# Denser PE share of the last expert-row sums, and a half-split final normalisation and store for the last token block

A Trainium2 kernel in raw Bass, reviewed for correctness before it was run.

## The reference

~~~python
import jax, jax.numpy as jnp
from jax import lax
import numpy as np
D_MODEL = 1024
BATCH = 1
SEQ = 512
DEPTH = 1
EPS = 1e-6
NEG_INF = -1e30
N_ATTN_HEADS = 8
ATTN_HEAD_DIM = 64
ATTN_V_DIM = 2 * ATTN_HEAD_DIM
QK_WIDTH = N_ATTN_HEADS * 2 * ATTN_HEAD_DIM
ATTN_WIDTH = N_ATTN_HEADS * ATTN_V_DIM
ROT_DIM = ATTN_HEAD_DIM // 4
ROPE_THETA = 500000.0
Q_BLOCK = 128
POOL_WINDOWS = (2, 4, 8, 16)
N_POOL_GROUPS = len(POOL_WINDOWS)
POOL_WIDTH = D_MODEL
POOL_GROUP_DIM = POOL_WIDTH // N_POOL_GROUPS
IN_WIDTH = 2 * QK_WIDTH + ATTN_WIDTH + POOL_WIDTH
N_BRANCHES = 2
N_MOD = 6
PEER_HEADS = 8
N_KEYS = 128
N_EXPERTS = N_KEYS * N_KEYS
PEER_QUERY_DIM = 256
PEER_HALF = PEER_QUERY_DIM // 2
PEER_TOPK = 16
PEER_TOKEN_BLOCK = 128
kernel_name = "hybrid_pool_diffattn_peer_block"
def rms_norm(x, gain):
    xf = x.astype(jnp.float32)
    y = xf * lax.rsqrt(jnp.mean(xf * xf, axis=-1, keepdims=True) + EPS)
    return (y * gain.astype(jnp.float32)).astype(x.dtype)
def rope_partial(t, cos, sin):
    half = ROT_DIM // 2
    c = cos[:, :, None, None, :]
    s = sin[:, :, None, None, :]
    t1 = t[..., :half].astype(jnp.float32)
    t2 = t[..., half:ROT_DIM].astype(jnp.float32)
    rot = jnp.concatenate([t1 * c - t2 * s, t2 * c + t1 * s], axis=-1).astype(t.dtype)
    return jnp.concatenate([rot, t[..., ROT_DIM:]], axis=-1)
def causal_multiscale_pool(xp):
    S = xp.shape[1]
    xf = xp.astype(jnp.float32)
    cs = jnp.cumsum(xf, axis=1)
    t = jnp.arange(S)
    outs = []
    for g, w in enumerate(POOL_WINDOWS):
        csg = cs[:, :, g]
        lag = jnp.pad(csg, ((0, 0), (w, 0), (0, 0)))[:, :S]
        cnt = jnp.minimum(t + 1, w).astype(jnp.float32)[None, :, None]
        outs.append((csg - lag) / cnt - xf[:, :, g])
    return jnp.stack(outs, axis=2).astype(xp.dtype)
def diff_attention(q, k, v, lam):
    S = q.shape[1]
    scale = ATTN_HEAD_DIM ** -0.5
    outs = []
    for i in range(S // Q_BLOCK):
        lo, hi = i * Q_BLOCK, (i + 1) * Q_BLOCK
        qb, kb, vb = q[:, lo:hi], k[:, :hi], v[:, :hi]
        s = jnp.einsum('bqhcd,bkhcd->bhcqk', qb, kb).astype(jnp.float32) * scale
        mask = (lo + jnp.arange(Q_BLOCK))[:, None] >= jnp.arange(hi)[None, :]
        p = jax.nn.softmax(jnp.where(mask, s, NEG_INF), axis=-1)
        a = p[:, :, 0] - lam * p[:, :, 1]
        outs.append(jnp.einsum('bhqk,bkhd->bqhd', a.astype(vb.dtype), vb))
    return jnp.concatenate(outs, axis=1)
def _peer_block(hb, ib, gb, down, up):
    u = down[ib]
    pre = jnp.einsum('td,thkd->thk', hb, u).astype(jnp.float32)
    w = (gb * jax.nn.gelu(pre, approximate=False)).astype(hb.dtype)
    return jnp.einsum('thk,thkd->td', w, up[ib])
def peer(h, w_query, sub_keys, down, up):
    B, S, D = h.shape
    T = B * S
    hf = h.reshape(T, D)
    q = (hf @ w_query).reshape(T, PEER_HEADS, 2, PEER_HALF)
    s = jnp.einsum('thpd,pkd->thpk', q, sub_keys).astype(jnp.float32)
    sv, si = lax.top_k(s, PEER_TOPK)
    cand = (sv[:, :, 0, :, None] + sv[:, :, 1, None, :]).reshape(T, PEER_HEADS, PEER_TOPK * PEER_TOPK)
    cand_idx = (si[:, :, 0, :, None] * N_KEYS + si[:, :, 1, None, :]).reshape(T, PEER_HEADS, PEER_TOPK * PEER_TOPK)
    top_s, top_pos = lax.top_k(cand, PEER_TOPK)
    idx = jnp.take_along_axis(cand_idx, top_pos, axis=-1)
    g = jax.nn.softmax(top_s, axis=-1)
    nb = T // PEER_TOKEN_BLOCK
    out = lax.map(
        lambda a: _peer_block(a[0], a[1], a[2], down, up),
        (hf.reshape(nb, PEER_TOKEN_BLOCK, D),
         idx.reshape(nb, PEER_TOKEN_BLOCK, PEER_HEADS, PEER_TOPK),
         g.reshape(nb, PEER_TOKEN_BLOCK, PEER_HEADS, PEER_TOPK)))
    return out.reshape(B, S, D)
def setup_inputs(seed: int = 0) -> dict:
    key = jax.random.key(seed)
    ks = jax.random.split(key, 26)
    f32 = jnp.float32
    D, L = D_MODEL, DEPTH
    def nrm(k, shape, scale):
        return jax.random.normal(k, shape, f32) * scale
    return {
        'x': nrm(ks[0], (BATCH, SEQ, D), 1.0),
        'c': nrm(ks[1], (BATCH, D), 1.0),
        'positions': jax.random.randint(ks[2], (BATCH, 1), 0, 4096, jnp.int32) + jnp.arange(SEQ, dtype=jnp.int32)[None, :],
        'norm_mix_gain': 1.0 + nrm(ks[3], (L, D), 0.05),
        'norm_ffn_gain': 1.0 + nrm(ks[4], (L, D), 0.05),
        'w_ada': nrm(ks[5], (L, D, N_MOD * D), D ** -0.5),
        'b_ada': nrm(ks[6], (L, N_MOD * D), 0.02),
        'w_in': nrm(ks[7], (L, D, IN_WIDTH), D ** -0.5),
        'w_gate': nrm(ks[8], (L, D, N_BRANCHES * D), D ** -0.5),
        'b_gate': nrm(ks[9], (L, N_BRANCHES * D), 0.02),
        'pool_w': nrm(ks[10], (L, N_POOL_GROUPS, POOL_GROUP_DIM, POOL_GROUP_DIM), POOL_GROUP_DIM ** -0.5),
        'pool_scale': 1.0 + nrm(ks[11], (L, POOL_WIDTH), 0.1),
        'lambda_q1': nrm(ks[12], (L, ATTN_HEAD_DIM), 0.1),
        'lambda_k1': nrm(ks[13], (L, ATTN_HEAD_DIM), 0.1),
        'lambda_q2': nrm(ks[14], (L, ATTN_HEAD_DIM), 0.1),
        'lambda_k2': nrm(ks[15], (L, ATTN_HEAD_DIM), 0.1),
        'attn_subln_gain': 1.0 + nrm(ks[16], (L, ATTN_WIDTH), 0.05),
        'w_branch_pool': nrm(ks[17], (L, POOL_WIDTH, D), POOL_WIDTH ** -0.5),
        'w_branch_attn': nrm(ks[18], (L, ATTN_WIDTH, D), ATTN_WIDTH ** -0.5),
        'w_out': nrm(ks[19], (L, D, D), D ** -0.5),
        'peer_w_query': nrm(ks[20], (L, D, PEER_HEADS * PEER_QUERY_DIM), D ** -0.5),
        'peer_sub_keys': nrm(ks[21], (L, 2, N_KEYS, PEER_HALF), PEER_HALF ** -0.5),
        'peer_down': nrm(ks[22], (L, N_EXPERTS, D), D ** -0.5),
        'peer_up': nrm(ks[23], (L, N_EXPERTS, D), 0.3),
        'final_norm_gain': 1.0 + nrm(ks[24], (D,), 0.05),
    }
def reference(x, c, positions, norm_mix_gain, norm_ffn_gain, w_ada, b_ada, w_in, w_gate, b_gate,
              pool_w, pool_scale, lambda_q1, lambda_k1, lambda_q2, lambda_k2, attn_subln_gain,
              w_branch_pool, w_branch_attn, w_out, peer_w_query, peer_sub_keys, peer_down, peer_up,
              final_norm_gain):
    B, S, D = x.shape
    inv_freq = ROPE_THETA ** (-jnp.arange(0, ROT_DIM, 2, dtype=jnp.float32) / ROT_DIM)
    ang = positions.astype(jnp.float32)[..., None] * inv_freq
    cos, sin = jnp.cos(ang), jnp.sin(ang)
    c_act = jax.nn.silu(c)
    for l in range(DEPTH):
        mod = (c_act @ w_ada[l] + b_ada[l]).reshape(B, N_MOD, D)
        shift_m, scale_m, gate_m, shift_f, scale_f, gate_f = [mod[:, i, None, :] for i in range(N_MOD)]
        h = rms_norm(x, norm_mix_gain[l]) * (1.0 + scale_m) + shift_m
        proj = h @ w_in[l]
        q, k, v, xp = jnp.split(proj, [QK_WIDTH, 2 * QK_WIDTH, 2 * QK_WIDTH + ATTN_WIDTH], axis=-1)
        pooled = causal_multiscale_pool(xp.reshape(B, S, N_POOL_GROUPS, POOL_GROUP_DIM))
        ya = jnp.einsum('bsgc,gcd->bsgd', pooled, pool_w[l]).reshape(B, S, POOL_WIDTH) * pool_scale[l]
        y_pool = ya @ w_branch_pool[l]
        lam_init = 0.8 - 0.6 * float(np.exp(-0.3 * l))
        lam = (jnp.exp(jnp.sum(lambda_q1[l] * lambda_k1[l]).astype(jnp.float32))
               - jnp.exp(jnp.sum(lambda_q2[l] * lambda_k2[l]).astype(jnp.float32)) + lam_init)
        qh = rope_partial(q.reshape(B, S, N_ATTN_HEADS, 2, ATTN_HEAD_DIM), cos, sin)
        kh = rope_partial(k.reshape(B, S, N_ATTN_HEADS, 2, ATTN_HEAD_DIM), cos, sin)
        vh = v.reshape(B, S, N_ATTN_HEADS, ATTN_V_DIM)
        o = diff_attention(qh, kh, vh, lam)
        o = rms_norm(o, attn_subln_gain[l].reshape(N_ATTN_HEADS, ATTN_V_DIM)) * (1.0 - lam_init)
        y_attn = o.reshape(B, S, ATTN_WIDTH) @ w_branch_attn[l]
        gates = jax.nn.sigmoid(h @ w_gate[l] + b_gate[l]).reshape(B, S, N_BRANCHES, D)
        merged = gates[:, :, 0] * y_pool + gates[:, :, 1] * y_attn
        x = x + gate_m * (merged @ w_out[l])
        h2 = rms_norm(x, norm_ffn_gain[l]) * (1.0 + scale_f) + shift_f
        x = x + gate_f * peer(h2, peer_w_query[l], peer_sub_keys[l], peer_down[l], peer_up[l])
    return rms_norm(x, final_norm_gain)
_drawn_inputs = setup_inputs
def setup_inputs(seed=0):
    import zlib
    import numpy as np
    out = dict(_drawn_inputs(seed))
    spreads = {}
    factors = {'b_gate': 8.0,
     'lambda_q1': 3.389,
     'lambda_q2': 8.0,
     'lambda_k2': 3.013,
     'attn_subln_gain': 3.405,
     'norm_ffn_gain': 3.048}
    for name, (base, spread) in spreads.items():
        noise = np.random.default_rng([zlib.crc32(name.encode()), seed]).standard_normal(out[name].shape)
        drawn = base * np.exp(spread * noise) if base else spread * noise
        out[name] = __import__('jax').numpy.asarray(drawn.astype(out[name].dtype))
    for name, factor in factors.items():
        out[name] = (out[name] * factor).astype(out[name].dtype)
    return out
~~~

## The kernel before

This version passed the check below.

Parts that the change does not touch are left out, as marked.

~~~python
import concourse.bass as bass
from concourse import mybir
from contextlib import ExitStack
import itertools
import numpy as np
P = 128
D = 1024
S = 512
KT = D // P
TB = S // P
CH = 256
HEADS = 8
HD = 64
ROT = 16
WINDOWS = (2, 4, 8, 16)
PADW = 16
NKEYS = 128
PH = 8
TOPK = 16
EPS = 1e-6
LAM_INIT = 0.8 - 0.6 * float(np.exp(-0.3 * 0))
GB = 2
DB = TB - GB
DT = DB * P
ET = 128
RING = 4
URING = 9
EARLY_SLOTS = (0, 1, 2, 3, 8, 9, 10)
STEP_SLOTS = (0, 1, 2, 3, 8)
SPARE = 11
SPARE_LAG = 6
SUM_STEPS = ()
EARLY_SUMS = len(SUM_STEPS)
PAIRS = 72
EXP_AT = 58
PICK_AT = 61
WIDEN_AT = (34, 42)
FIRST_CREDIT = -7.0
DOTS_EXP = 3
SPREAD_AT = 64
STEP_DOTS = 2
MORE_DOTS = 4
DOTS_PICK = 9
EARLY_DOTS = 112
LATE_DOTS = 256
POOLED = 8
GELU_AT = 100
WIDEN_ROWS_AT = 80
ROUTE_PER_DOT = 0.95
HALF = {"queryA": 0, "queryB": 1}
HT = S // 2
SUM_PE = tuple(range(219, 244, 3)) + tuple(range(245, 252, 2))
SUM_JOIN = 253
DIAG_LEAD = 4
Y_AT = {150: 0, 222: 2, 229: 3}
SQUARE_AT = {150: 0, 222: 2, 229: 3}
SCALE_AT = {160: 0, 227: 2, 234: 3}
OUT_ORDER = (0, 2, 3, 1)
NEG = -3.0e38
MASKED = -1.0e30
MAGIC = 12582912.0
TWO_PI = (6.28125, 0.0019350051879882812, 3.0199157663446332e-07)
PI_BELOW = 3.1415925
C_ID, C_MASK, C_FREQ, C_INV, C_IOTA = 0, 128, 256, 257, 273
C_W = 273 + 128
K_C, K_BADA, K_BGATE, K_PSCALE, K_GMIX, K_GFFN, K_SUBLN = 0, 8, 56, 72, 80, 88, 96
K_W = 104
STAGES = (("xp", 4), ("gateA", 4), ("pool", 1), ("branchP", 4), ("q", 4), ("k", 4), ("v", 4),
          ("gateB", 4), ("branchA", 4), ("out", 4), ("queryA", 8), ("queryB", 8))
def chunk_plan():
    plan = []
    for s, n in STAGES:
        if s == "q":
            plan += [(t, c) for c in range(4) for t in ("q", "k", "v")]
        elif s not in ("k", "v"):
            plan += [(s, c) for c in range(n)]
    return plan
CHUNKS = chunk_plan()
FIRST = {s: CHUNKS.index((s, 0)) for s, _ in STAGES}
ADA_LATE = {("xp", 1): 1, ("xp", 2): 1, ("xp", 3): 1, ("branchP", 0): 1, ("branchP", 1): 1, ("branchP", 2): 1,
# ... lines 81 to 90 left out
STREAM = stream_plan()
AT = {item: n for n, item in enumerate(STREAM)}
RAW_SLOTS = 3
OUTSIDE = 8
ADA_BANK = (7, 5, 7, 7, 7, 7)
ADA_BEFORE_X = 1
POOL_CHUNKS = [FIRST["queryA"] + c for c in range(POOLED) if c != 1]
POOL_ITEMS = [AT["w", n] for n in POOL_CHUNKS]
WOVEN = FIRST["q"]
WOVEN_END = FIRST["branchA"]
SLOTS = range(-12, 4 * (WOVEN_END - WOVEN) - 12)
PAIR_SLOTS = ((0, 1, 3, 4, 6, 7, 9, 10), (0, 1, 3, 4, 6, 7, 9, 10), (0, 1, 3, 4, 6, 7, 9, 10),
              (0, 1, 2, 3, 4, 5, 6, 7))
UNITS = [(h, qb) for h in range(HEADS) for qb in range(TB)]
UNIT_AT = {12 * c + s: 8 * c + n for c in range(4) for n, s in enumerate(PAIR_SLOTS[c])}
TURN_AT = {12 * (c - 1) + s: 4 * c + r for c in range(4) for r, s in enumerate((5, 7, 10, 13))}
POST_AT = 47
TR_AFTER, PV_AFTER = 2, 3
def slot_of(g):
    return WOVEN + (g + 12) // 4, (g + 12) % 4
QUAD_STEP = [SPREAD_AT + q * (ET - SPREAD_AT) // (DT // 4) for q in range(DT // 4)]
# ... lines 112 to 127 left out
ROWS = row_plan()
def summed(g):
    if g in SUM_PE:
        return "pe", SUM_PE.index(g) + 1
    return "dve", g + 1 - sum(1 for m in SUM_PE if m <= g)
def score_before(s, c):
    return (8 * HALF[s] + c - 1,)
X1_AT = {("queryA", 0): (0, 2), ("queryA", 1): (4, 6), ("queryA", 2): (1, 3), ("queryA", 3): (5, 7)}
OUT_HALVES = ((6, 0), (7, 0), (6, 1), (7, 1))
# ... lines 137 to 159 left out
TILES = tile_plan()
TILE_AT = {(k, i): n for n, (k, i, _) in enumerate(TILES)}
# ... lines 162 to 169 left out
BANK, BEFORE = bank_plan()
# ... lines 171 to 174 left out
def layer(nc, consts, chans, rows, xT_d, pos_d, subk_d, ada_d, wdram, downT, down, up, x1d, gated, out):
    f32, f32r = mybir.dt.float32, mybir.dt.float32r
    i32, u32, bf16 = mybir.dt.int32, mybir.dt.uint32, mybir.dt.bfloat16
    ALU, ACT, AX = mybir.AluOpType, mybir.ActivationFunctionType, mybir.AxisListType
    with ExitStack() as ctx:
        def sem(name):
            return ctx.enter_context(nc.semaphore(name))
        region = ctx.enter_context(nc.sbuf_tensor("region_base", [P, 1], f32))
        base = 64
        taken = [0]
        def place(name, shape, dt, kb):
            lead = int(kb * 1024) - base
            with ExitStack() as tmp:
                if lead > 0:
                    tmp.enter_context(nc.sbuf_tensor(name + "_lead", [P, lead // 4], f32))
                t = tmp.enter_context(nc.sbuf_tensor(name, shape, dt))
            return t
        low = [0.25]
        def small(name, shape, dt=f32):
            words = int(np.prod(shape[1:]))
            t = place(name, shape, dt, low[0])
# ... lines 196 to 236 left out
        kT = place("kT", [P, 4, S], f32, 108)
        v_t = place("v_t", [P, 2, TB, CH], f32, 116)
        comb = place("comb", [P, 2, S], f32, 124)
        combT = place("combT", [P, 2, S], f32, 128)
# ... lines 241 to 256 left out
        xpT = place("xpT", [P, KT, PADW + S], f32, 164)
        o_tok = place("o_tok", [P, TB, D], f32, 164)
        xR = place("xR", [P, KT, S], f32, 164)
        sq2 = place("sq2", [P, 2, S], f32, 164)
# ... lines 261 to 282 left out
        start_f = scratch("start_f", [P, 2, PH, TOPK])
        rowij = scratch("rowij", [P, 2, P])
        top_h = scratch("top_h", [P, 2, PH, 2, TOPK], bf16)
        best_h = scratch("best_h", [P, PH, 2, TOPK], bf16)
        iota_h = scratch("iota_h", [P, TOPK, TOPK], bf16)
        top_x = [place(f"top_x{n}", [P, PH * 2, TOPK, TOPK], bf16, kb) for n, kb in enumerate((92, 76))]
        hot = place("hot", [P, PH * 2, TOPK, TOPK], bf16, 84)
        h2row = place("h2row", [P, GB, D], f32, 140)
        stream = place("stream", [P, RING, D], f32, 164)
        ring = [place(f"ring{n}", [P, D], f32, kb)
                for n, kb in enumerate((180, 184, 188, 192, 148, 152, 156, 160, rope_at, 132, 136, 140))]
        bias_row = place("bias_row", [P, D], f32, 197)
        at = [196.0]
        picked = scratch("picked", [P, DB, 3, P], f32, 199)
        ijT = scratch("ijT", [P, DB, 2, P], f32, 201)
        gT = scratch("gT", [P, DB, P], f32, 202)
        gneg = scratch("gneg", [P, DB, P], f32, 203)
        accum = place("accum", [P, GB, D], f32, 196)
        at = [204.0]
        pre = scratch("pre", [P, GB, P], f32, 207)
        idx = scratch("idx", [P, GB, P], i32, 207)
        share = scratch("share", [P, GB, P], f32, 207)
        expsum = small("expsum", [P, TB, PH])
        fin_ss = small("fin_ss", [P, 3, TB])
        one_row = small("one_row", [P, P])
        x1stage = place("x1stage", [P, TB, D], f32, 180)
        x1tok = place("x1tok", [P, TB, D], f32, 12)
        yrow = place("yrow", [P, TB, D], f32, 28)
        gate_fin = place("gate_fin", [P, D], f32, 44)
        gain_row = place("gain_row", [P, D], f32, 48)
        junk = place("junk", [P, D], f32, 52)
        bank = ctx.enter_context(nc.psum_tensor("bank", [P, 8, S], f32))
        const_in = sem("const_in")
        chan_in = sem("chan_in")
        ada_in = [sem(f"ada_in{n}") for n in range(OUTSIDE)]
        lo_half = sem("lo_half")
        pos_in = sem("pos_in")
        xT_in = sem("xT_in")
        xR_in = sem("xR_in")
        row_in = sem("row_in")
        raw_in = [sem(f"raw_in{n}") for n in range(RAW_SLOTS)]
        raw_free = sem("raw_free")
        hi_ready = sem("hi_ready")
        lo_ready = sem("lo_ready")
        tile_ready = sem("tile_ready")
        act_emptied = sem("act_emptied")
        dve_emptied = sem("dve_emptied")
        cact_ready = sem("cact_ready")
        ones_ready = sem("ones_ready")
# ... lines 332 to 373 left out
        idx_ready = sem("idx_ready")
        pick_ready = sem("pick_ready")
        pickT_ready = sem("pickT_ready")
        pickTs_ready = sem("pickTs_ready")
        stream_in = [sem(f"stream_in{n}") for n in range(RING)]
        tile_used = sem("tile_used")
        ge_ready = sem("ge_ready")
        oh_ready = sem("oh_ready")
        ohw_ready = sem("ohw_ready")
        gel_used = sem("gel_used")
        weighed = sem("weighed")
        gcopied = sem("gcopied")
        gmm = sem("gmm")
        w_ready = sem("w_ready")
        ring_in = [sem(f"ring_in{n}") for n in range(len(ring))]
        dot_done = sem("dot_done")
        pre_ready = sem("pre_ready")
        gel_ready = sem("gel_ready")
        sum_done = sem("sum_done")
        pe_summed = sem("pe_summed")
        diag_ready = sem("diag_ready")
        share_ready = sem("share_ready")
        psum_done = sem("psum_done")
        fin_in = sem("fin_in")
        rows_wide = sem("rows_wide")
        rows_ready = sem("rows_ready")
        y_ready = sem("y_ready")
        ss_ready = sem("ss_ready")
        out_ready = sem("out_ready")
        out_stored = sem("out_stored")
        block = ctx.enter_context(nc.Block())
        def wait_emptied(eng, kind, index):
            who, n = emptied(kind, index)
            eng.wait_ge(act_emptied if who == "act" else dve_emptied, n)
        def raw_arrived(eng, n):
            m = n - OUTSIDE
            if m < 0:
                eng.wait_ge(ada_in[n], 16)
            else:
                eng.wait_ge(raw_in[m % RAW_SLOTS], 16 * (m // RAW_SLOTS + 1))
        def raw_at(n):
            return ada_raw[n][:, :] if n < OUTSIDE else raw[:, (n - OUTSIDE) % RAW_SLOTS, :]
        def raw_w(n):
            return raw_at(AT["w", n]).rearrange("p (k n) -> p k n", k=KT)
        N_OP = dict(norm1=0, pooled=8, ya=16, o=24, merged=32, norm2=40)
        QUERY = FIRST["queryA"]
        QUERY_B = FIRST["queryB"]
        N_MEAN = dict(norm1=0, norm2=1)
        row_slot, row_round, row_prior = {}, {}, {}
        def place_rows():
# ... lines 424 to 426 left out
            for t, row in enumerate(ROWS):
# ... lines 428 to 435 left out
                row_slot[row], row_round[row] = slot, used[slot]
                row_prior[row] = ROWS[last_use[slot]] if last_use[slot] >= 0 else None
                last_use[slot] = t
        def row_arrived(eng, kind, g):
# ... lines 440 to 442 left out
        def w_done(eng, n):
            stage, c = CHUNKS[n]
            last = {"pool": 7, "v": c * TB + TB - 1}.get(stage, 2 * c + 1 + 2 * ((stage, c) == ("out", 3)))
            eng.wait_ge(tile_ready, TILE_AT[stage, last] + 1)
        @block.sync
        def _(sp):
            sp.dma_start(chan[:, :], chans).then_inc(chan_in, 16)
            for n, item in enumerate(STREAM):
# ... lines 451 to 474 left out
                    wait_emptied(sp, "gaterow", 1)
                    sp.dma_start(gated, bias_row[0:1, :]).then_inc(gate_stored, 16)
                if item == ("w", QUERY + 5):
                    wait_emptied(sp, "x1tok", 7)
                    sp.dma_start(x1d, x1stage[:, :, :]).then_inc(x1_stored, 16)
                if item == ("w", FIRST["branchA"] + 1):
                    sp.wait_ge(ahi_ready, N_OP["o"] + 8)
                    sp.dma_start(xR[:, :, :], xT_d).then_inc(xR_in, 16)
            sp.wait_ge(part_ready, 24 + 2 * KT)
            for n in range(2 * ET):
                if n >= RING:
                    sp.wait_ge(tile_used, n - RING + 1)
                src = downT[n] if n < ET else up[(n - ET) * P:(n - ET + 1) * P, :]
                sp.dma_start(stream[:, n % RING, :], src).then_inc(stream_in[n % RING], 16)
                if n == 2:
                    wait_emptied(sp, "score", 15)
                if n == ET + 64:
                    sp.wait_ge(x1_stored, 16)
                    sp.wait_ge(gate_stored, 16)
                    sp.dma_start(x1tok[:, :, :], x1d).then_inc(fin_in, 16)
                    sp.dma_start(gate_fin[0:1, :], gated).then_inc(fin_in, 16)
                    sp.dma_start(gain_row[0:1, :], rows[0:1, 0:D]).then_inc(fin_in, 16)
            for tb in range(TB):
                sp.wait_ge(out_ready, tb + 1)
                sp.dma_start(out[OUT_ORDER[tb]], yrow[:, OUT_ORDER[tb], :]).then_inc(out_stored, 16)
            sp.wait_ge(out_stored, 16 * TB)
        @block.tensor
        def _(pe):
            def mm3(dst, lhi, llo, rhi, rlo, first, last):
                pe.matmul(dst, lhi, rhi, start=first, stop=False)
                pe.matmul(dst, lhi, rlo, start=False, stop=False)
                return pe.matmul(dst, llo, rhi, start=False, stop=last)
            def free_bank(t):
                if BEFORE[t] is not None:
                    wait_emptied(pe, *TILES[BEFORE[t]][:2])
            def mean(rhs, b=6):
                for k in range(len(rhs)):
                    last = pe.matmul(bank[:, b, :], ones[:, :], rhs[k], start=(k == 0),
                                     stop=(k == len(rhs) - 1))
                last.then_inc(mean_ready, 1)
            def ada_columns(j, units=0):
                pe.wait_ge(ada_acc, j + 1)
                if j >= 2:
                    pe.wait_ge(ada_done, j)
                if units:
                    pe.wait_ge(o_ready, units)
                for m in range(KT):
                    last = pe.matmul(bank[:, ADA_BANK[j], 3 * P + m:3 * P + m + 1], acc_ada[:, j % 2, m * P:(m + 1) * P],
                                     ones[:, 0:1], start=True, stop=True)
                last.then_inc(ada_col, 1)
# ... lines 525 to 571 left out
            def o_columns(h):
# ... lines 573 to 575 left out
                if h >= 2:
                    pe.wait_ge(alo_ready, N_OP["o"] + h - 1)
                for tb in range(TB):
                    last = pe.transpose(bank[:, 6 + h % 2, tb * P:(tb + 1) * P],
                                        o_tok[:, tb, h * P:(h + 1) * P], ident)
# ... lines 581 to 811 left out
        def _(act):
            def whi_make(n):
# ... lines 814 to 816 left out
                if n >= 2:
                    w_done(act, n - 2)
                act.activation(whi[:, n % 2], raw_w(n), ACT.Copy).then_inc(hi_ready, 1)
            def tile(kind, i):
                t = TILE_AT[kind, i]
                act.wait_ge(tile_ready, t + 1)
                return bank[:, BANK[t], :]
            def root(n, scale):
                act.wait_ge(mean_ready, n + 1)
                act.activation(rms1[:, :], bank[:, 6, :], ACT.Sqrt, bias=eps_t[:, :], scale=scale)\
                   .then_inc(root_ready, 1)
            def norm2_root(half):
                act.wait_ge(mean_ready, N_MEAN["norm2"] + half + 1)
                act.wait_ge(root_used, 1)
                act.activation(rms1[:, half * HT:(half + 1) * HT], bank[:, 6 + half, 0:HT], ACT.Sqrt,
                               bias=eps_t[:, :], scale=1.0 / D).then_inc(root_ready, 1)
            act.wait_ge(chan_in, 16)
            act.activation(cact[:, :], chan[:, K_C:K_C + KT], ACT.Silu).then_inc(cact_ready, 1)
            act.wait_ge(xT_in, 16)
            for k in range(KT):
                act.activation(sq1[:, k, :], xT[:, k, :], ACT.Square).then_inc(sq_ready, 1)
            act.wait_ge(ones_ready, 1)
            root(0, 1.0 / D)
# ... lines 840 to 851 left out
            def pooled_high(i):
                act.wait_ge(part_ready, 8 + i + 1)
                act.activation(r1_hi[:, i, :], pool_y[:, i % 2, :], ACT.Copy).then_inc(ahi_ready, 1)
            def exps(u):
                n, par = (UNITS[u][1] + 1) * P, u % 2
# ... lines 857 to 859 left out
                for x in range(2):
                    act.activation(prob[:, par, x, 0:n], bank[:, 2 + 2 * par + x, 0:n], ACT.Exp,
                                   bias=att_bias[:, par, x:x + 1], scale=HD ** -0.5,
                                   accum_out=att_sum[:, u, x:x + 1]).then_inc(prob_ready, 1)
            def turned(u):
                n = (UNITS[u][1] + 1) * P
                act.wait_ge(tr_ready, u + 1)
                if u >= 2:
                    act.wait_ge(pv_ready, u - 1)
                act.activation(combT[:, u % 2, 0:n], bank[:, 6, 0:n], ACT.Copy).then_inc(trs_ready, 1)
            def o_out(u):
                h, qb = UNITS[u]
                src = bank[:, 7, 0:P]
                act.wait_ge(pv_ready, u + 1)
                act.activation(o_junk[:, :], src, ACT.Square, accum_out=o_sum[:, u:u + 1])
                act.activation(o_tok[:, qb, h * P:(h + 1) * P], src, ACT.Copy).then_inc(o_ready, 1)
            def o_scale(h):
                if h == 0:
# ... lines 878 to 883 left out
            def o_high(h):
                act.wait_ge(oT_ready, h + 1)
                act.activation(r1_hi[:, h, :], bank[:, 6 + h % 2, :], ACT.Identity, bias=0.0,
                               scale=gain_o[:, h:h + 1]).then_inc(ahi_ready, 1)
            def woven_tile(stage, i):
                if stage == "gateB":
                    if i == 6:
                        act.wait_ge(rot_used, 16)
                    act.activation(sigB[:, i, :], tile(stage, i), ACT.Identity,
                                   bias=chan[:, K_BGATE + KT + i:K_BGATE + KT + i + 1]).then_inc(act_emptied, 1)
                elif stage == "v":
                    c, tb = i // TB, i % TB
                    src = tile(stage, i)
                    if c >= 2 and tb == 0:
                        act.wait_ge(pv_ready, 8 * (c - 1))
                    act.activation(v_t[:, c % 2, tb, :], src[:, 0:CH], ACT.Copy).then_inc(act_emptied, 1)
                else:
                    c, m = i // 2, i % 2
                    n = 4 * c + m + (2 if stage == "k" else 0)
                    src = tile(stage, i)
                    if n >= 2:
                        act.wait_ge(rot_used, n - 1)
                    act.activation(q_raw[:, n % 2, :], src, ACT.Copy).then_inc(act_emptied, 1)
            def woven(g):
                n, j = slot_of(g)
# ... lines 909 to 924 left out
                if g == POST_AT:
                    act.wait_ge(post_ready, 1)
                    act.activation(o_root[:, :], o_root[:, :], ACT.Sqrt).then_inc(oroot_ready, 1)
                if g > POST_AT:
                    first = 2 * (g - POST_AT - 1)
# ... lines 930 to 946 left out
            def h2_high(half, between={}):
                toks = slice(half * HT, (half + 1) * HT)
                for k in range(KT):
# ... lines 950 to 952 left out
                    act.activation(hT_hi[:, k, toks], h2T[:, k, toks], ACT.Identity,
                                   bias=modc[:, 24 + k:25 + k]).then_inc(ahi_ready, 1)
            def h2_shift(half):
                toks = slice(half * HT, (half + 1) * HT)
                for k in range(KT):
# ... lines 958 to 961 left out
                    act.activation(h2T[:, k, toks], h2T[:, k, toks], ACT.Identity,
                                   bias=modc[:, 24 + k:25 + k]).then_inc(h2_ready, 1)
            def widen(n, part):
                if part == 0:
# ... lines 966 to 970 left out
                act.activation(top_x[n % 2][:, heads], src.unsqueeze(3).broadcast_to([P, PH, TOPK, TOPK]),
                               ACT.Copy).then_inc(top_wide, 1)
            def score_out(u):
                src = tile("score", u)
# ... lines 975 to 978 left out
            for n, (stage, c) in enumerate(CHUNKS):
# ... lines 980 to 998 left out
                elif stage == "gateA":
                    for m in range(2):
# ... lines 1001 to 1003 left out
                        act.activation(mergedP[:, i, :], tile(stage, i), ACT.Sigmoid,
                                       bias=chan[:, K_BGATE + i:K_BGATE + i + 1]).then_inc(act_emptied, 1)
                elif stage == "pool":
                    for i in range(8):
                        src = tile(stage, i)
                        act.activation(ya_hi[:, i, :], src, ACT.Identity, bias=0.0,
                                       scale=chan[:, K_PSCALE + i:K_PSCALE + i + 1]).then_inc(ahi_ready, 1)
                elif stage == "branchA":
                    for m in range(2):
                        i = 2 * c + m
                        act.wait_ge(part_ready, 16 + i + 1)
                        act.activation(hT_hi[:, i, :], tmpo[:, i, :], ACT.Copy).then_inc(ahi_ready, 1)
                elif stage == "out" and c == 3:
                    act.activation(lamt[:, 0:1], eps_t[:, :], ACT.Sqrt)
# ... lines 1018 to 1020 left out
                elif stage in HALF:
# ... lines 1022 to 1030 left out
                    if (stage, c) in (("queryA", 4), ("queryA", 6)):
                        for k in range(c - 4, c - 2):
                            if k == 0:
                                act.wait_ge(part_ready, 24 + 2 * KT)
                            act.activation(h2row[:, k // 2, (k % 2) * S:(k % 2 + 1) * S],
                                           tile("h2tok", k), ACT.Copy).then_inc(act_emptied, 1)
                    for m in range(2):
                        if c >= 2 or stage == "queryB":
# ... lines 1039 to 1055 left out
            def pick_out(b):
                act.wait_ge(pickT_ready, b + 1)
                act.activation(ijT[:, b, 0, :], bank[:, 6 + b, 0:P], ACT.Copy, bias=0.0, scale=-1.0)
                act.activation(ijT[:, b, 1, :], bank[:, 6 + b, P:2 * P], ACT.Copy)
                act.activation(gneg[:, b, :], bank[:, 6 + b, 2 * P:3 * P], ACT.Copy, bias=0.0, scale=-1.0)
                act.activation(gT[:, b, :], bank[:, 6 + b, 2 * P:3 * P], ACT.Copy).then_inc(pickTs_ready, 1)
            def weighted_hots(q):
                par, b, t0 = q % 2, q * 4 // P, q * 4 % P
                if q >= 2:
                    act.wait_ge(gmm, q - 1)
                for n in range(4):
                    act.activation(h2T[:, 4 * par + n, P:2 * P], cst[:, C_IOTA:C_IOTA + P], ACT.Abs,
                                   bias=ijT[:, b, 0, t0 + n:t0 + n + 1])
                act.drain()
                for n in range(4):
                    t = t0 + n
                    last = act.activation(h2T[:, 4 * par + n, P:2 * P], h2T[:, 4 * par + n, P:2 * P], ACT.Relu,
                                          bias=gT[:, b, t:t + 1], scale=gneg[:, b, t:t + 1])
                last.then_inc(ohw_ready, 1)
            def copy_rest(q, i):
                act.wait_ge(weighed, q + 1)
                if i + 1 < ET:
                    act.activation(wmat[:, i + 1:ET, 4 * q:4 * q + 4],
                                   bank[:, 6 + q % 2, :].rearrange("p (t i) -> p i t", t=4)[:, i + 1:ET, :], ACT.Copy)
                act.drain()
                act.sem_inc(gcopied, 1)
            for i in range(ET):
                if i in for_tile:
                    widen(*for_tile[i])
                if i == EXP_AT:
                    act.wait_ge(routes_done, 1)
                    for n in range(TB):
                        exponentials(n)
                if i == PICK_AT + 1:
# ... lines 1090 to 1101 left out
                act.drain()
                act.sem_inc(ge_ready, 1)
                for q in quads_at(i + 1):
                    weighted_hots(q)
                for q in quads_at(i):
                    copy_rest(q, i)
            gelu_dots(1)
            act.wait_ge(rows_wide, 1)
            for n, row in enumerate((gate_fin, gain_row)):
                last = act.activation(row[:, :], bank[:, 4 + 2 * n:6 + 2 * n, :].rearrange("p a b -> p (a b)"), ACT.Copy)
            last.then_inc(rows_ready, 1)
            def square(tb, n):
                act.wait_ge(y_ready, n)
                act.activation(junk[:, :], yrow[:, tb, :], ACT.Square, accum_out=fin_ss[:, 0, tb:tb + 1])
                act.drain()
                act.activation(fin_ss[:, 1, tb:tb + 1], fin_ss[:, 0, tb:tb + 1], ACT.Sqrt, bias=eps_t[:, :],
                               scale=1.0 / D).then_inc(ss_ready, 1)
            act.wait_ge(share_ready, GB)
            for g in range(GB * P):
                if g + DIAG_LEAD in SUM_PE:
                    n = SUM_PE.index(g + DIAG_LEAD)
                    if n >= 2:
                        act.wait_ge(pe_summed, n - 1)
                    act.activation(diag[:, n % 2, :], ident, ACT.Copy, bias=0.0,
                                   scale=share[:, 1, g + DIAG_LEAD - P:g + DIAG_LEAD - P + 1]).then_inc(diag_ready, 1)
                if g in SQUARE_AT:
                    square(SQUARE_AT[g], sorted(SQUARE_AT).index(g) + 1)
            square(1, TB)
        @block.vector
        def _(dve):
            def ada_chunk(j, r):
                n = AT["ada", j, r]
                raw_arrived(dve, n)
                if j >= 2 and r == 0:
                    dve.wait_ge(ada_col, j - 1)
                for k in range(2):
                    ada_add(j, r, k)
            def ada_add(j, r, k):
                n = AT["ada", j, r]
                acc = acc_ada[:, j % 2, :]
                src = raw_at(n)[:, k * D:(k + 1) * D]
                col = cact[:, 2 * r + k:2 * r + k + 1]
                if r == 0 and k == 0:
                    last = dve.tensor_scalar(acc, src, col, None, ALU.mult)
                else:
                    last = dve.scalar_tensor_tensor(acc, src, col, acc, ALU.mult, ALU.add)
                if k and n >= OUTSIDE:
                    last.then_inc(raw_free, 1)
                dve.drain()
                if k and r == 3:
                    dve.sem_inc(ada_acc, 1)
            def ada_first(j, r):
                raw_arrived(dve, AT["ada", j, r])
# ... lines 1155 to 1173 left out
            def wlo_part(n, part):
                ks = slice(part * (KT // 2), (part + 1) * (KT // 2))
                if part == 0:
                    dve.wait_ge(hi_ready, n + 1)
# ... lines 1178 to 1181 left out
            def follow_weights(n):
                if n not in POOL_CHUNKS:
# ... lines 1184 to 1186 left out
                    dve.drain()
                    dve.sem_inc(raw_free, 1)
            def ada_after(n):
                return list(itertools.takewhile(lambda item: item[0] == "ada", STREAM[AT["w", n] + 1:]))
# ... lines 1191 to 1204 left out
            def inverse_root(n, dst=rms1[:, :]):
                dve.wait_ge(root_ready, n + 1)
                dve.reciprocal(dst, dst)
                dve.drain()
            def lo_part(dst, src, hi, count, scalar=None, op=ALU.add):
                dve.wait_ge(ahi_ready, count)
                if scalar is None:
# ... lines 1212 to 1519 left out
            def dots(count, upto=GB * P):
                for g in range(done[0], min(done[0] + count, upto)):
                    b, k = g // P, g % P
                    row = row_arrived(dve, "down", g)
                    dve.tensor_tensor_reduce(out=row[:, :], in0=row[:, :],
                                             in1=h2row[:, b, :], scale=1.0, scalar=0.0, op0=ALU.mult,
                                             op1=ALU.add, accum_out=pre[:, b, k:k + 1]).then_inc(dot_done, 1)
                    done[0] = g + 1
            credit = [FIRST_CREDIT]
# ... lines 1529 to 1680 left out
            def shares(b):
                dve.wait_ge(gel_ready, b + 1)
                dve.tensor_tensor(share[:, b, :], share[:, b, :], pre[:, b, :], ALU.mult)
                dve.drain()
                dve.sem_inc(share_ready, 1)
            assert done[0] == EARLY_DOTS, done
            for q in quads_at(SPREAD_AT):
                one_hots(q)
            for i in range(SPREAD_AT, ET):
# ... lines 1690 to 1694 left out
                if i == ET - 1:
                    dve.drain()
                    dve.sem_inc(w_ready, 1)
                dots(STEP_DOTS + (i % MORE_DOTS == 0))
                if i == GELU_AT - 4:
                    assert done[0] >= P, done
                    dve.drain()
                    dve.sem_inc(pre_ready, 1)
                if i == GELU_AT + 4:
                    shares(0)
            assert done[0] == LATE_DOTS, done
            dots(GB * P)
            dve.drain()
            dve.sem_inc(pre_ready, 1)
            def y_make(tb):
                if tb == 0:
                    dve.wait_ge(fin_in, 48)
                    dve.wait_ge(rows_ready, 1)
                if tb == 2:
                    dve.wait_ge(psum_done, 1)
                src = accum[:, tb, :] if tb < GB else \
                    bank[:, 2 * (tb - GB):2 * (tb - GB) + 2, :].rearrange("p a b -> p (a b)")
                dve.tensor_tensor(yrow[:, tb, :], src, gate_fin[:, :], ALU.mult)
                dve.drain()
                dve.tensor_tensor(yrow[:, tb, :], yrow[:, tb, :], x1tok[:, tb, :], ALU.add)\
                   .then_inc(y_ready, 1)
                dve.drain()
            def scale_out(tb, n):
                dve.wait_ge(ss_ready, n)
                dve.reciprocal(fin_ss[:, 2, tb:tb + 1], fin_ss[:, 1, tb:tb + 1])
                dve.drain()
                dve.scalar_tensor_tensor(yrow[:, tb, :], yrow[:, tb, :], fin_ss[:, 2, tb:tb + 1],
                                         gain_row[:, :], ALU.mult, ALU.mult).then_inc(out_ready, 1)
            for g in range(GB * P):
                b, k = g // P, g % P
                if g in Y_AT:
                    y_make(Y_AT[g])
                if g in SCALE_AT:
                    scale_out(SCALE_AT[g], sorted(SCALE_AT).index(g) + 1)
                if g == SUM_JOIN:
                    dve.wait_ge(pe_summed, len(SUM_PE))
                    dve.tensor_tensor(accum[:, 1, :], bank[:, 4:6, :].rearrange("p a b -> p (a b)"), accum[:, 1, :],
                                      ALU.add)
                    dve.drain()
                if g in SUM_PE:
                    continue
                row = row_arrived(dve, "up", g)
                if k == 0:
                    last = dve.tensor_scalar(accum[:, b, :], row[:, :], share[:, b, k:k + 1], None, ALU.mult)
                else:
                    last = dve.scalar_tensor_tensor(accum[:, b, :], row[:, :], share[:, b, k:k + 1],
                                                    accum[:, b, :], ALU.mult, ALU.add)
                last.then_inc(sum_done, 1)
                if g == P // 2:
                    shares(1)
                dve.drain()
            y_make(1)
            dve.tensor_tensor(x1tok[:, 1, :], yrow[:, 1, :], gain_row[:, :], ALU.mult)
            dve.drain()
            dve.wait_ge(ss_ready, TB)
            dve.reciprocal(fin_ss[:, 2, 1:2], fin_ss[:, 1, 1:2])
            dve.drain()
            dve.tensor_scalar(yrow[:, 1, :], x1tok[:, 1, :], fin_ss[:, 2, 1:2], None, ALU.mult).then_inc(out_ready, 1)
        @block.gpsimd
        def _(pool):
            def gather(table, b, k, slot):
                pool.indirect_dma_start(
                    out=ring[slot][:, :], out_offset=None, in_=table,
                    in_offset=bass.IndirectOffsetOnAxis(ap=idx[:, b, k:k + 1], axis=0))\
                    .then_inc(ring_in[slot], 16)
            def wlo_first():
                pool.wait_ge(hi_ready, 1)
                pool.tensor_tensor(wlo[:, 0, :, 0:P], raw_w(0)[:, :, 0:P], whi[:, 0].bitcast(f32)[:, :, 0:P],
                                   ALU.subtract).then_inc(lo_half, 1)
            def wlo_make(n):
                pool.wait_ge(lo_ready, n)
                pool.wait_ge(hi_ready, n + 1)
                pool.tensor_tensor(wlo[:, n % 2].rearrange("p a b -> p (a b)"),
                                   raw_w(n).rearrange("p a b -> p (a b)"),
                                   whi[:, n % 2].bitcast(f32).rearrange("p a b -> p (a b)"), ALU.subtract)\
                    .then_inc(lo_ready, 1)
                pool.drain()
                pool.sem_inc(qraw_free, 1)
            def partners(n):
                c, r = n // 4, n % 4
                wait_emptied(pool, "q" if r < 2 else "k", 2 * c + r % 2)
                if n >= 2:
# ... lines 1782 to 1793 left out
            for kind, g in ROWS:
# ... lines 1795 to 1798 left out
                if kind == "down" and g == 0:
                    pool.wait_ge(x1_stored, 16)
                if prior is None and RING <= slot < 8:
                    pool.wait_ge(gmm, DT // 4)
                elif prior is not None and prior[0] == "down":
                    pool.wait_ge(dot_done, prior[1] + 1)
                elif prior is not None:
                    who, n = summed(prior[1])
                    pool.wait_ge(pe_summed if who == "pe" else sum_done, n)
                gather(down if kind == "down" else up, b, k, slot)
def constants():
# ... lines 1810 to 1812 left out
    for p in range(P):
        r = p % HD
        if r < ROT:
            c[p, C_FREQ] = inv[r % (ROT // 2)] * (-1.0 if r < ROT // 2 else 1.0)
    c[:, C_MASK:C_MASK + P] = np.where(np.arange(P)[:, None] >= np.arange(P)[None, :], 0.0, MASKED)
    c[:, C_INV:C_INV + 16] = 1.0 / np.arange(1, 17)
    c[:, C_IOTA:C_IOTA + P] = np.arange(P)
    return c
def kernel(**inputs):
# ... lines 1822 to 1855 left out
    t = {k: nc.dram_tensor("in_" + k, v.shape, mybir.dt.from_np(v.dtype), kind="ExternalInput").ap()
         for k, v in arrays.items()}
    gated = nc.dram_tensor("gated", (1, D), mybir.dt.float32, kind="Internal").ap()
    x1d = nc.dram_tensor("x1d", (P, TB, D), mybir.dt.float32, kind="Internal").ap()
    out = nc.dram_tensor("out", (TB, P, D), mybir.dt.float32, kind="ExternalOutput").ap()
# ... lines 1861 to 1866 left out
~~~

## The change

The tail of the kernel is shortened in two ways. The tensor engine now takes every second row from 219 to 251 of the gathered expert sums, 17 rows instead of 13, so the vector engine has fewer rows left to fold in. For token block 1, the residual add is split into two column halves so that the scalar engine can square the first while the second is being added. The partial mean plus EPS is carried in `fin_half` as the bias of the closing square root. The last scaling is shared between the vector and scalar engines, and each half is stored by its own DMA.

~~~diff
--- before.py
+++ after.py
@@ -48,9 +48,9 @@
 WIDEN_ROWS_AT = 80
 ROUTE_PER_DOT = 0.95
 HALF = {"queryA": 0, "queryB": 1}
 HT = S // 2
-SUM_PE = tuple(range(219, 244, 3)) + tuple(range(245, 252, 2))
+SUM_PE = tuple(range(219, 252, 2))
 SUM_JOIN = 253
 DIAG_LEAD = 4
 Y_AT = {150: 0, 222: 2, 229: 3}
 SQUARE_AT = {150: 0, 222: 2, 229: 3}
@@ -303,8 +303,9 @@
         idx = scratch("idx", [P, GB, P], i32, 207)
         share = scratch("share", [P, GB, P], f32, 207)
         expsum = small("expsum", [P, TB, PH])
         fin_ss = small("fin_ss", [P, 3, TB])
+        fin_half = small("fin_half", [P, 1])
         one_row = small("one_row", [P, P])
         x1stage = place("x1stage", [P, TB, D], f32, 180)
         x1tok = place("x1tok", [P, TB, D], f32, 12)
         yrow = place("yrow", [P, TB, D], f32, 28)
@@ -394,8 +395,10 @@
         diag_ready = sem("diag_ready")
         share_ready = sem("share_ready")
         psum_done = sem("psum_done")
         fin_in = sem("fin_in")
+        fin_rec = sem("fin_rec")
+        half_scaled = sem("half_scaled")
         rows_wide = sem("rows_wide")
         rows_ready = sem("rows_ready")
         y_ready = sem("y_ready")
         ss_ready = sem("ss_ready")
@@ -495,10 +498,15 @@
                     sp.dma_start(gate_fin[0:1, :], gated).then_inc(fin_in, 16)
                     sp.dma_start(gain_row[0:1, :], rows[0:1, 0:D]).then_inc(fin_in, 16)
             for tb in range(TB):
                 sp.wait_ge(out_ready, tb + 1)
-                sp.dma_start(out[OUT_ORDER[tb]], yrow[:, OUT_ORDER[tb], :]).then_inc(out_stored, 16)
-            sp.wait_ge(out_stored, 16 * TB)
+                if tb == TB - 1:
+                    sp.dma_start(out[1, :, 0:S], yrow[:, 1, 0:S]).then_inc(out_stored, 16)
+                    sp.wait_ge(half_scaled, 1)
+                    sp.dma_start(out[1, :, S:D], yrow[:, 1, S:D]).then_inc(out_stored, 16)
+                else:
+                    sp.dma_start(out[OUT_ORDER[tb]], yrow[:, OUT_ORDER[tb], :]).then_inc(out_stored, 16)
+            sp.wait_ge(out_stored, 16 * (TB + 1))
         @block.tensor
         def _(pe):
             def mm3(dst, lhi, llo, rhi, rlo, first, last):
                 pe.matmul(dst, lhi, rhi, start=first, stop=False)
@@ -1125,9 +1133,20 @@
                     act.activation(diag[:, n % 2, :], ident, ACT.Copy, bias=0.0,
                                    scale=share[:, 1, g + DIAG_LEAD - P:g + DIAG_LEAD - P + 1]).then_inc(diag_ready, 1)
                 if g in SQUARE_AT:
                     square(SQUARE_AT[g], sorted(SQUARE_AT).index(g) + 1)
-            square(1, TB)
+            act.wait_ge(y_ready, TB)
+            act.activation(junk[:, 0:S], yrow[:, 1, 0:S], ACT.Square, accum_out=fin_ss[:, 0, 1:2])
+            act.drain()
+            act.activation(fin_half[:, :], fin_ss[:, 0, 1:2], ACT.Identity, bias=eps_t[:, :], scale=1.0 / D)
+            act.wait_ge(y_ready, TB + 1)
+            act.activation(junk[:, S:D], yrow[:, 1, S:D], ACT.Square, accum_out=fin_ss[:, 0, 1:2])
+            act.drain()
+            act.activation(fin_ss[:, 1, 1:2], fin_ss[:, 0, 1:2], ACT.Sqrt, bias=fin_half[:, :],
+                           scale=1.0 / D).then_inc(ss_ready, 1)
+            act.wait_ge(fin_rec, 1)
+            act.activation(yrow[:, 1, S:D], x1tok[:, 1, S:D], ACT.Copy, bias=0.0,
+                           scale=fin_ss[:, 2, 1:2]).then_inc(half_scaled, 1)
         @block.vector
         def _(dve):
             def ada_chunk(j, r):
                 n = AT["ada", j, r]
@@ -1747,15 +1766,23 @@
                 last.then_inc(sum_done, 1)
                 if g == P // 2:
                     shares(1)
                 dve.drain()
-            y_make(1)
+            dve.tensor_tensor(yrow[:, 1, :], accum[:, 1, :], gate_fin[:, :], ALU.mult)
+            dve.drain()
+            for half in range(2):
+                cols = slice(half * S, (half + 1) * S)
+                dve.tensor_tensor(yrow[:, 1, cols], yrow[:, 1, cols], x1tok[:, 1, cols], ALU.add)\
+                   .then_inc(y_ready, 1)
+            dve.drain()
             dve.tensor_tensor(x1tok[:, 1, :], yrow[:, 1, :], gain_row[:, :], ALU.mult)
             dve.drain()
             dve.wait_ge(ss_ready, TB)
             dve.reciprocal(fin_ss[:, 2, 1:2], fin_ss[:, 1, 1:2])
             dve.drain()
-            dve.tensor_scalar(yrow[:, 1, :], x1tok[:, 1, :], fin_ss[:, 2, 1:2], None, ALU.mult).then_inc(out_ready, 1)
+            dve.sem_inc(fin_rec, 1)
+            dve.tensor_scalar(yrow[:, 1, 0:S], x1tok[:, 1, 0:S], fin_ss[:, 2, 1:2], None, ALU.mult)\
+               .then_inc(out_ready, 1)
         @block.gpsimd
         def _(pool):
             def gather(table, b, k, slot):
                 pool.indirect_dma_start(
~~~

## The check

The check is the build for the chip, then a run in the instruction-level simulator with its race detector on. The run must end, and the outputs must be finite and agree with the reference within bounds. The ways it can end:

A. it passes
B. a data race: two accesses to the same memory (SBUF, PSUM or DRAM) that nothing orders, a PSUM bank conflict among them
C. a semaphore race: a wait that different increments can meet, or an increment or clear that is not ordered with a wait and can change what the wait sees
D. deadlock or hang: instructions wait on each other for ever, whether the build finds the cycle, the simulator stops, or the run times out
E. NaN or inf turns up in an output or on the way
F. wrong values: finite, but they differ from the reference by more than the check allows
G. a read of memory that was never written or still holds another tile's data, or an access out of bounds
H. the build refuses the kernel: no space, an operand or instruction that the hardware rules do not allow, or a check of the builder such as low-precision accumulation
I. the chip stops the program with an error

## The review, before the run

**PE row set.** `range(219, 252, 2)` gives 17 rows, 219 to 251. `summed` derives both counters from `SUM_PE`. The DVE count subtracts the PE rows at or below g, so the pool's waits on `pe_summed` and `sum_done` follow the new set. The join at 253 waits for `len(SUM_PE)`, after the last PE row. Neither g = 0 nor g = 128 is in the set, so the initial `tensor_scalar` writes stay on DVE.

**Steps that moved into or out of the set.** At 227 `scale_out(2)` and at 229 `y_make(3)` run before the `continue`, so they survive. Rows 222 and 234 return to DVE.

**Deadlock.**
- `diag` row n is made at g = 215 + 2n and waits for `pe_summed` n−1.
- ACT reaches `square` at 222 with diags for 219 to 225 issued. It needs DVE only at 222, which needs rows below 222.
- ACT reaches `square` at 229 after n = 7, row 233, which waits for six PE sums, up to row 229.
- DVE blocks at 234 for `ss_ready` 3. By then it has summed every DVE row through 233. Row 229 needs only an older occupant of its ring slot to be consumed.
- No cycle appears, provided the PE loop, which is not shown, is driven by `SUM_PE`.

**`y_ready`.** Blocks 0, 2 and 3 give 3 and the two halves give 4 and 5. ACT waits for `TB` and then `TB + 1`. All increments come from DVE in order.

**`ss_ready`, `out_ready`, `out_stored`.** Three squares plus the new Sqrt make 4. Three `scale_out` calls plus the last `tensor_scalar` make 4. Three full stores plus two halves make 80, which is `16 * (TB + 1)`.

**`yrow[:, 1]`.**
- The product is drained before the two adds, and the adds touch disjoint columns.
- ACT squares half 0 while DVE writes half 1, with no overlap.
- DVE overwrites 0:S only after `ss_ready` 4, which follows both squares.
- ACT overwrites S:D only after `fin_rec`. DVE raises `fin_rec` after draining its read of `yrow`, its write of `x1tok` and the reciprocal.
- Each store waits for its own writer, through `out_ready` or `half_scaled`.

**`x1tok[:, 1]`.** The adds read it, a drain follows, and then DVE overwrites it. ACT reads it after `fin_rec`.

**`fin_half`.** The first square drains before Identity reads its sum. Identity's write is followed by the second square and another drain before Sqrt uses it as bias. The value is first/D + EPS, and Sqrt adds second/D, so EPS enters once. This relies on `accum_out` overwriting. The earlier use of fresh `fin_ss` columns, with no seed shown, fits that.

**Least trusted place.** Identity reads `fin_ss[:, 0, 1:2]`, and the second Square writes the same word as its accumulator output with only `act.wait_ge(y_ready, TB + 1)` between. That wait does not depend on Identity. It is a write after a read on one engine. The Trainium skill's PSUM page says the ScalarE queue is strict FIFO, and the accumulated sum is available only after the Square's 512 columns. The older read therefore comes first. Reads after writes do need the drains, and those are present. A detector that also flags same-engine write-after-read is the remaining risk.

**PSUM.** PE writes banks 4 and 5 while DVE reads 0 to 3 for blocks 2 and 3. The join reads 4:6 after all PE sums.

**Operands and space.** Copy with a `[P, 1]` scale is already used for `diag`, and an AP bias for `eps_t`. `fin_half` adds one small slot and moves `one_row`. The limit of the small region is not shown, but one word is unlikely to cross it. Two more semaphores look within the 256 on the core, of which some are reserved.

**Numerics.** Four more rows go through the same diagonal matmul, and only the summation order changes.

Chances: A 0.87, B 0.05, C 0.01, D 0.02, E 0.005, F 0.02, G 0.01, H 0.01, I 0.005.

Forecast: A.

## The result

The version failed with a data race.

~~~text
RaceCondition: Single-core race (core 0)
WRITE(fin_ss) without proper synchronization with prior op READ(fin_ss) which is Activation instruction #1251, but this WRITE is only synchronized with Activation instructions through #1250.
Prior Instruction I-9310 : ACT Activation out=[dt.float32@fin_half_set:[[1, 128], [1, 1]]] in=[dt.float32@fin_ss_set+1:[[12, 128], [1, 1]], dt.float32@eps_t_set:[[1, 128], [1, 1]], 0.0009765625, 0] func=ActivationFunctionType.Identity 
Current Instruction I-9312 : ACT Activation wait:S[y_ready]>=5 out=[dt.float32@junk_set+512:[[1024, 128], [1, 512]], dt.float32@fin_ss_set+1:[[12, 128], [1, 1]]] in=[dt.float32@yrow_set+1536:[[4096, 128], [1, 512]], 0, 1, 0] func=ActivationFunctionType.Square 
~~~

## The repair

A later version passed the same check. Against the failing version:

~~~diff
--- before.py
+++ after.py
@@ -298,19 +298,19 @@
         gT = scratch("gT", [P, DB, P], f32, 202)
         gneg = scratch("gneg", [P, DB, P], f32, 203)
         accum = place("accum", [P, GB, D], f32, 196)
         at = [204.0]
         pre = scratch("pre", [P, GB, P], f32, 207)
         idx = scratch("idx", [P, GB, P], i32, 207)
         share = scratch("share", [P, GB, P], f32, 207)
         expsum = small("expsum", [P, TB, PH])
         fin_ss = small("fin_ss", [P, 3, TB])
-        fin_half = small("fin_half", [P, 1])
+        fin_half = small("fin_half", [P, 2])
         one_row = small("one_row", [P, P])
         x1stage = place("x1stage", [P, TB, D], f32, 180)
         x1tok = place("x1tok", [P, TB, D], f32, 12)
         yrow = place("yrow", [P, TB, D], f32, 28)
         gate_fin = place("gate_fin", [P, D], f32, 44)
         gain_row = place("gain_row", [P, D], f32, 48)
         junk = place("junk", [P, D], f32, 52)
         bank = ctx.enter_context(nc.psum_tensor("bank", [P, 8, S], f32))
         const_in = sem("const_in")
@@ -1129,25 +1129,25 @@
                 if g + DIAG_LEAD in SUM_PE:
                     n = SUM_PE.index(g + DIAG_LEAD)
                     if n >= 2:
                         act.wait_ge(pe_summed, n - 1)
                     act.activation(diag[:, n % 2, :], ident, ACT.Copy, bias=0.0,
                                    scale=share[:, 1, g + DIAG_LEAD - P:g + DIAG_LEAD - P + 1]).then_inc(diag_ready, 1)
                 if g in SQUARE_AT:
                     square(SQUARE_AT[g], sorted(SQUARE_AT).index(g) + 1)
             act.wait_ge(y_ready, TB)
-            act.activation(junk[:, 0:S], yrow[:, 1, 0:S], ACT.Square, accum_out=fin_ss[:, 0, 1:2])
+            act.activation(junk[:, 0:S], yrow[:, 1, 0:S], ACT.Square, accum_out=fin_half[:, 0:1])
             act.drain()
-            act.activation(fin_half[:, :], fin_ss[:, 0, 1:2], ACT.Identity, bias=eps_t[:, :], scale=1.0 / D)
+            act.activation(fin_half[:, 1:2], fin_half[:, 0:1], ACT.Identity, bias=eps_t[:, :], scale=1.0 / D)
             act.wait_ge(y_ready, TB + 1)
             act.activation(junk[:, S:D], yrow[:, 1, S:D], ACT.Square, accum_out=fin_ss[:, 0, 1:2])
             act.drain()
-            act.activation(fin_ss[:, 1, 1:2], fin_ss[:, 0, 1:2], ACT.Sqrt, bias=fin_half[:, :],
+            act.activation(fin_ss[:, 1, 1:2], fin_ss[:, 0, 1:2], ACT.Sqrt, bias=fin_half[:, 1:2],
                            scale=1.0 / D).then_inc(ss_ready, 1)
             act.wait_ge(fin_rec, 1)
             act.activation(yrow[:, 1, S:D], x1tok[:, 1, S:D], ACT.Copy, bias=0.0,
                            scale=fin_ss[:, 2, 1:2]).then_inc(half_scaled, 1)
         @block.vector
         def _(dve):
             def ada_chunk(j, r):
                 n = AT["ada", j, r]
                 raw_arrived(dve, n)
~~~

## Which parts matter

Each of these was run through the same check:

- only the part of the repair at lines 307 to 307 (from `fin_half = small("fin_half", [P, 1])`) of the failing version: was refused by the build ("AssertionError: activation free size mismatch: AP[0] has 2 elements per partition, AP[1] has 1 elements per partition /   line 1889, in kernel: layer(nc, t["consts"], t["chans"], t["rows"], t["xT"], t["pos"], t["subk"], t["ada"], wdram, /   line 819, in layer: @block.scalar")
- only the part of the repair at lines 1138 to 1140 (from `act.activation(junk[:, 0:S], yrow[:, 1, 0:S], ACT.Square, accum_out=fi`) of the failing version: was refused by the build ("IndexError: slice (Some(1), Some(2), None) for dimension 1 is out of range [0, 1] for [128, 1] /   line 1889, in kernel: layer(nc, t["consts"], t["chans"], t["rows"], t["xT"], t["pos"], t["subk"], t["ada"], wdram, /   line 819, in layer: @block.scalar")
- only the part of the repair at lines 1144 to 1144 (from `act.activation(fin_ss[:, 1, 1:2], fin_ss[:, 0, 1:2], ACT.Sqrt, bias=fi`) of the failing version: was refused by the build ("IndexError: slice (Some(1), Some(2), None) for dimension 1 is out of range [0, 1] for [128, 1] /   line 1889, in kernel: layer(nc, t["consts"], t["chans"], t["rows"], t["xT"], t["pos"], t["subk"], t["ada"], wdram, /   line 819, in layer: @block.scalar")
- the repair without its part at lines 307 to 307 (from `fin_half = small("fin_half", [P, 1])`) of the failing version: was refused by the build ("IndexError: slice (Some(1), Some(2), None) for dimension 1 is out of range [0, 1] for [128, 1] /   line 1889, in kernel: layer(nc, t["consts"], t["chans"], t["rows"], t["xT"], t["pos"], t["subk"], t["ada"], wdram, /   line 819, in layer: @block.scalar")
- the repair without its part at lines 1138 to 1140 (from `act.activation(junk[:, 0:S], yrow[:, 1, 0:S], ACT.Square, accum_out=fi`) of the failing version: was refused by the build ("AssertionError: activation free size mismatch: AP[0] has 2 elements per partition, AP[1] has 1 elements per partition /   line 1889, in kernel: layer(nc, t["consts"], t["chans"], t["rows"], t["xT"], t["pos"], t["subk"], t["ada"], wdram, /   line 819, in layer: @block.scalar")
- the repair without its part at lines 1144 to 1144 (from `act.activation(fin_ss[:, 1, 1:2], fin_ss[:, 0, 1:2], ACT.Sqrt, bias=fi`) of the failing version: was refused by the build ("AssertionError: activation bias must be a scalar (free_size=1), got 2 /   line 1889, in kernel: layer(nc, t["consts"], t["chans"], t["rows"], t["xT"], t["pos"], t["subk"], t["ada"], wdram, /   line 819, in layer: @block.scalar")

## Why

**The two instructions.** The message names a read and a later write of one word of `fin_ss`, both on ACT.

- `fin_ss` is `[P, 3, TB]`, which is 12 floats per partition. `fin_ss_set+1:[[12, 128], [1, 1]]` is therefore `fin_ss[:, 0, 1:2]`.
- The prior instruction is the `Identity` with output `fin_half` and scale 0.0009765625 = 1/1024: `act.activation(fin_half[:, :], fin_ss[:, 0, 1:2], ACT.Identity, bias=eps_t[:, :], scale=1.0 / D)`.
- The current instruction reads `yrow_set+1536` = 1·1024 + 512 and writes `junk_set+512`. It is the second half: `act.activation(junk[:, S:D], yrow[:, 1, S:D], ACT.Square, accum_out=fin_ss[:, 0, 1:2])`.

**The order of events.**

1. The first Square writes its sum into the word. `act.drain()` follows, so Identity's read of that sum is ordered.
2. Identity, Activation instruction #1251, reads the word.
3. `act.wait_ge(y_ready, TB + 1)` comes next, shown in the message as `wait:S[y_ready]>=5`.
4. The second Square overwrites the same word with its own accumulator output.

Nothing between steps 2 and 4 waits for Identity to finish. `y_ready` is raised by DVE after the residual adds, and those adds do not depend on Identity. The last drain on ACT stands before Identity. That agrees with "only synchronized with Activation instructions through #1250", one short of #1251. The hazard is a write after a read on one engine, and the detector does not accept program order for this pair.

The previous version could not meet it. `square` writes a separate column of `fin_ss[:, 0, ...]` for each block, once. The change is what gave column 1 two sums in turn.

**What the repair does.** The first Square now accumulates into `fin_half[:, 0:1]`, and Identity reads that and writes `fin_half[:, 1:2]`. The second Square is then the only writer of `fin_ss[:, 0, 1:2]` in this tail, and nothing reads that word before it. The conflicting pair no longer shares a word, so this is a cure and not a silencing of the check.

The lines that carry the cure are the changed Square and Identity at 1138 to 1140. Widening `fin_half` to two columns provides the room, and `bias=fin_half[:, 1:2]` follows the value to its new column.

The runs of parts show that the three pieces form one unit. Each piece alone, and each repair with one piece missing, was refused by the build with a size or slice error. None of those runs reached the race detector. They therefore show that the pieces need each other, and the choice of the curing lines rests on the code and the message.

**What has nothing to do with it.** The repaired version passes and still holds the new `SUM_PE`, the split residual add, `fin_rec`, `half_scaled` and the two half stores.

**Not settled.** An `act.drain()` after Identity would probably order the pair too, since the drain before it appears to have carried the synchronisation to #1250 (not run). The output does not show whether the detector treats an ordinary output the same way as an accumulator output. It also does not show whether the failing version's values were right.

## On a chip

Harm on a chip looks unlikely, though nothing shown measures it. The Trainium skill's PSUM page says the ScalarE queue is strict FIFO, and its page "ScalarE: Activation LUTs" gives 0.833 ns per element with back-to-back ACTIVATEs overlapping by about 93 ns. The 512-column Square streams for about 427 ns before its sum is complete, so Identity's one-element read should come well earlier; if it ever did not, the norm of block 1 would be wrong.

## The review in hindsight

The review named the exact pair under "Least trusted place" but forecast A and gave B only 0.05. It wrote: "That wait does not depend on Identity. It is a write after a read on one engine." That was the whole fault.

The step that went wrong came soon after: "The older read therefore comes first." It answered the suspicion with an argument about hardware timing, although the check includes a race detector that asks for a recorded ordering. With no evidence either way, it took same-engine write-after-read to be probably exempt, while granting that same-engine read-after-write is not.

Its own last sentence, "A detector that also flags same-engine write-after-read is the remaining risk", left the suspicion open. No line of code closed it.

The code showed the gap before any run. There is no `act.drain()` between Identity and the second Square, and the only wait there is on a DVE count that does not depend on Identity. The old `square` was no precedent, because it writes each column of `fin_ss[:, 0, ...]` once.

## What to carry to other kernels

When one reduction is split in two, check whether the second partial reuses the accumulator word of the first. If it does, something must order the reader of the first partial before the second writer, on the same engine too. A wait on another engine's semaphore does not help unless that engine's increment depends on the reader having finished. Giving each partial its own word removed the reported pair here; the reads of each word and any later reuse of it still have to be checked for ordering. An argument from FIFO order or timing did not satisfy the race detector here.
